# A change to a kernel

A Trainium2 kernel in raw Bass. Each change is traced through the code before it is run; then its result is given, and at the end why.

## The inputs

From the reference program:

~~~python
D_MODEL = 1024
BATCH = 1
SEQ = 1024
DEPTH = 1
DEC_BATCH = 1
DEC_SEQ = 64
PAST_LEN = 256
CHUNK = 64
D_ATTN = D_MODEL // 2
SB_HEADS = 8
SB_HEAD_DIM = D_ATTN // SB_HEADS
SB_BLOCK = 128
D_POOL = D_MODEL - D_ATTN
POOL_WINDOWS = (2, 4, 8, 16)
N_POOL_GROUPS = len(POOL_WINDOWS)
POOL_GROUP = D_POOL // N_POOL_GROUPS
POOL_HIST = max(POOL_WINDOWS) - 1
D_IN = 3 * D_ATTN + D_POOL
N_KEYS = 128
N_EXPERTS = N_KEYS * N_KEYS
PEER_HEADS = 8
PEER_TOPK = 16
PEER_KEY_DIM = 256
KEY_HALF = PEER_KEY_DIM // 2
PEER_BLOCK = 256
EPS = 1e-6
kernel_name = 'hybrid_stickbreak_pool_peer_stream_step'
_drawn_inputs = setup_inputs
def setup_inputs(seed: int = 0) -> dict:
    key = jax.random.key(seed)
    ks = jax.random.split(key, 24)
    n = lambda i, shape: jax.random.normal(ks[i], shape, jnp.float32)
    return {
        'x_prompt': n(0, (BATCH, SEQ, D_MODEL)),
        'x_sample': n(1, (DEC_BATCH, DEC_SEQ, D_MODEL)),
        'cache_k': n(2, (DEPTH, DEC_BATCH, PAST_LEN, SB_HEADS, SB_HEAD_DIM)),
        'cache_v': n(3, (DEPTH, DEC_BATCH, PAST_LEN, SB_HEADS, SB_HEAD_DIM)),
        'state_pool': n(4, (DEPTH, DEC_BATCH, POOL_HIST, D_POOL)),
        'c_prompt': n(5, (BATCH, D_MODEL)),
        'c_sample': n(6, (DEC_BATCH, D_MODEL)),
        'w_ada': n(7, (DEPTH, D_MODEL, 6 * D_MODEL)) * (0.5 * D_MODEL ** -0.5),
        'b_ada': n(8, (DEPTH, 6 * D_MODEL)) * 0.01,
        'g_pre1': 1.0 + 0.05 * n(9, (DEPTH, D_MODEL)),
        'g_post1': 1.0 + 0.05 * n(10, (DEPTH, D_MODEL)),
        'g_pre2': 1.0 + 0.05 * n(11, (DEPTH, D_MODEL)),
        'g_post2': 1.0 + 0.05 * n(12, (DEPTH, D_MODEL)),
        'w_in': n(13, (DEPTH, D_MODEL, D_IN)) * D_MODEL ** -0.5,
        'g_out_a': 1.0 + 0.05 * n(14, (DEPTH, D_ATTN)),
        'g_out_b': 1.0 + 0.05 * n(15, (DEPTH, D_POOL)),
        'w_pool': n(16, (DEPTH, N_POOL_GROUPS, POOL_GROUP, POOL_GROUP)) * POOL_GROUP ** -0.5,
        'pool_scale': 1.0 + 0.1 * n(17, (DEPTH, D_POOL)),
        'w_out': n(18, (DEPTH, D_MODEL, D_MODEL)) * D_MODEL ** -0.5,
        'w_query': n(19, (DEPTH, D_MODEL, PEER_HEADS * PEER_KEY_DIM)) * D_MODEL ** -0.5,
        'sub_keys': n(20, (DEPTH, 2, PEER_HEADS, N_KEYS, KEY_HALF)) * KEY_HALF ** -0.5,
        'u_experts': n(21, (DEPTH, N_EXPERTS, D_MODEL)) * D_MODEL ** -0.5,
        'v_experts': n(22, (DEPTH, N_EXPERTS, D_MODEL)) * D_MODEL ** -0.5,
    }
def setup_inputs(seed=0):
    import zlib
    import numpy as np
    out = dict(_drawn_inputs(seed))
    spreads = {}
    factors = {'cache_k': 3.035, 'g_post2': 4.098}
    for name, (base, spread) in spreads.items():
        noise = np.random.default_rng([zlib.crc32(name.encode()), seed]).standard_normal(out[name].shape)
        drawn = base * np.exp(spread * noise) if base else spread * noise
        out[name] = __import__('jax').numpy.asarray(drawn.astype(out[name].dtype))
    for name, factor in factors.items():
        out[name] = (out[name] * factor).astype(out[name].dtype)
    return out
~~~

## The kernel

This version passes the check below. Parts that the changes do not touch are left out, as marked.

~~~python
from contextlib import ExitStack
import concourse.bass as bass
from concourse import mybir
ALU = mybir.AluOpType
ACT = mybir.ActivationFunctionType
F32 = mybir.dt.float32
U32 = mybir.dt.uint32
AX_X = mybir.AxisListType.X
P = 128
D = 1024
SEQ = 1024
DEC = 64
# ... lines 13 to 26 left out
PH = 8
# ... lines 28 to 41 left out
TILES = [(P * t, P) for t in range(NT)] + [(SEQ, DEC)]
# ... lines 43 to 60 left out
def build(nc, A):
    with ExitStack() as outer:
        def sem(name):
            return outer.enter_context(nc.semaphore(name))
        def dram(name, shape):
            return nc.dram_tensor(name, shape, F32).ap()
        def sbuf(stack, name, shape, dt=F32):
            return stack.enter_context(nc.sbuf_tensor(name, shape, dt))
# ... lines 69 to 79 left out
        with ExitStack() as right:
            with ExitStack() as early:
# ... lines 82 to 87 left out
                S["oT"] = right.enter_context(nc.sbuf_tensor("oT", [P, KC, TOK], F32, side="right"))
                projection(nc, A, S)
            S["aux"] = sbuf(late, "aux", [P, 3 * D])
            S["w_out"] = right.enter_context(nc.sbuf_tensor("w_out_sb", [P, KC, D], F32, side="right"))
# ... lines 92 to 102 left out
            S["find"] = Find(nc, S, late)
            output(nc, A, S)
        experts(nc, A, S)
def modulation(nc, A, S):
# ... lines 107 to 113 left out
    NTILE = len(TILES)
    with ExitStack() as st:
# ... lines 116 to 124 left out
        msq = sb("msq1", [P, NTILE])
        rs = sb("rs1", [P, NTILE])
        tmp = sb("tmp1", [P, NTILE])
# ... lines 128 to 165 left out
        def _(act):
# ... lines 167 to 178 left out
            for t, (_, rows) in enumerate(TILES):
# ... lines 180 to 191 left out
                if t + 2 < NTILE:
# ... lines 193 to 195 left out
        def _(dve):
# ... lines 197 to 219 left out
            for c in range(NCH):
                if c + 1 < NTILE:
# ... lines 222 to 225 left out
                if c < NTILE:
# ... lines 227 to 233 left out
        def _(pe):
# ... lines 235 to 247 left out
            for c in range(NCH):
# ... lines 249 to 254 left out
                if c < NTILE:
                    transposes(c)
def newton(own, nc, mean_sq, y, t):
    own.add(nc.vector.scalar_tensor_tensor(out=t, in0=y, scalar=mean_sq, in1=y, op0=ALU.mult, op1=ALU.mult))
# ... lines 259 to 261 left out
def projection(nc, A, S):
# ... lines 263 to 266 left out
    NTILE = len(TILES)
    jobs = [(kind, f, r) for kind in "kqp" for f in range(FA) for r in range(len(RANGES))]
    jobs += [("v", t, None) for t in range(NTILE)]
# ... lines 270 to 739 left out
class Find:
# ... lines 741 to 785 left out
    def scores(self, pe, n, h):
        nc = self.nc
        pe.wait_ge(self.q_ready, n * PH + (h + 1))
        if not (is_sample(n) and h < 2):
            pe.wait_ge(self.s_read, n * PH + (h - 1))
        for side in range(2):
            last = nc.tensor.matmul(self.ps_s[h % 2][:, side * P:(side + 1) * P], self.qTs[:, side, :],
                                    self.keys[:, 2 * h + side, :], start=True, stop=True, skip_group_check=True)
        last.then_inc(self.s_done, 1)
    def take_q(self, act, n, h):
        nc = self.nc
        act.wait_ge(self.q_done, n * PH + (h + 1))
        if not (is_sample(n) and h == 0):
            act.wait_ge(self.s_done, n * PH + h)
        nc.scalar.activation(self.qTs[:, :, :], self.ps_q[:, 0:2 * P].rearrange("p (k t) -> p k t", k=2), ACT.Copy)\
            .then_inc(self.q_ready, 1)
    def exp_gate(self, act, n, h):
        act.wait_ge(self.gate_ask, n * PH + (h + 1))
        self.nc.scalar.activation(self.gexp[:, :], self.gexp[:, :], ACT.Exp).then_inc(self.gate_exp, 1)
    def top16(self, own, passed, chains):
        nc = self.nc
        def step(ops):
            for op in ops[:-1]:
                own.add(op())
            own.link_apart(ops[-1](), passed)
        step([lambda v=v, src=src: nc.vector.max(v[:, 0:8], src) for v, src, _, _ in chains])
        for v, src, rep, index in chains:
            own.add(nc.vector.max_index(index[:, 0:8], v[:, 0:8], src))
            own.add(nc.vector.match_replace(rep, v[:, 0:8], src, LOWEST))
        own.pass_apart(passed)
        step([lambda v=v, rep=rep: nc.vector.max(v[:, 8:16], rep) for v, _, rep, _ in chains])
        step([lambda v=v, rep=rep, index=index: nc.vector.max_index(index[:, 8:16], v[:, 8:16], rep)
              for v, _, rep, index in chains])
    def search(self, own, dve, passed, n, h):
        nc = self.nc
        s = self.ps_s[h % 2]
        dve.wait_ge(self.s_done, n * PH + (h + 1))
        dve.sem_inc(passed, 1)
        self.top16(own, passed, [(self.v16[:, side, :], s[:, side * P:(side + 1) * P], self.srep[:, side, :],
                                  self.i16[:, side, :]) for side in range(2)])
        dve.sem_inc(self.s_read, 1)
        own.add(nc.vector.tensor_copy(self.i16f[:, :, :], self.i16[:, :, :]))
        own.link_apart(nc.vector.tensor_tensor(self.cand[:, :, :], self.v16[:, 0, :, None].broadcast_to([P, TOPK, TOPK]),
                                               self.v16[:, 1, None, :].broadcast_to([P, TOPK, TOPK]), ALU.add),
                       passed)
        flat = self.cand[:, :, :].rearrange("p a b -> p (a b)")
        self.top16(own, passed, [(self.best[:, :], flat, self.crep[:, :, :].rearrange("p a b -> p (a b)"),
                                  self.sel[:, :])])
        nc.vector.tensor_scalar(self.gexp[:, :], self.best[:, :], self.best[:, 0:1], None, ALU.subtract)\
            .then_inc(self.gate_ask, 1)
        own.add(nc.vector.tensor_scalar(self.selij[:, 0, :], self.sel[:, :], 4, None, ALU.logical_shift_right))
        own.link(nc.vector.tensor_scalar(self.selij[:, 1, :], self.sel[:, :], TOPK - 1, None, ALU.bitwise_and))
        own.link(nc.vector.tensor_copy(self.selijf[:, :, :], self.selij[:, :, :]))
        own.link(nc.vector.tensor_tensor(
            self.onehot[:, :, :], self.selijf[:, :, :].rearrange("p s k -> p (s k)")[:, :, None]
            .broadcast_to([P, 2 * TOPK, TOPK]),
            self.iota[:, None, :].broadcast_to([P, 2 * TOPK, TOPK]), ALU.is_equal))
        for side in range(2):
            at = self.onehot[:, side * TOPK:(side + 1) * TOPK, :]
            own.add(nc.vector.tensor_tensor(at, at, self.i16f[:, side, None, :].broadcast_to([P, TOPK, TOPK]),
                                            ALU.mult))
        own.wait()
        own.link(nc.vector.tensor_reduce(self.picked[:, :, :].rearrange("p s k -> p (s k)"), self.onehot[:, :, :],
                                         AX_X, ALU.add))
        own.link(nc.vector.scalar_tensor_tensor(out=self.idxf[:, :], in0=self.picked[:, 0, :], scalar=float(NKEY),
                                                in1=self.picked[:, 1, :], op0=ALU.mult, op1=ALU.add))
        if is_sample(n):
            for half in range(2):
                p, c = slice(DEC * half, DEC * (half + 1)), slice(width(0) * h, width(0) * (h + 1))
                nc.vector.tensor_copy(self.idx0[p, c], self.idxf[p, :].rearrange("p (k s) -> p k s", s=2)[:, :, half])\
                    .then_inc(self.idx_ready, 1)
        else:
            if not isinstance(n, int) or n > 1:
                dve.wait_ge(self.v_used, slots(n - 1, 0) + TOPK * (h + 1))
            nc.vector.tensor_copy(self.idx[:, TOPK * h:TOPK * (h + 1)], self.idxf[:, :]).then_inc(self.idx_ready, 1)
        dve.wait_ge(self.gate_exp, n * PH + (h + 1))
        own.link(nc.vector.tensor_reduce(self.gsum[:, :], self.gexp[:, :], AX_X, ALU.add))
        own.link(nc.vector.reciprocal(self.gsum[:, :], self.gsum[:, :]))
        if is_sample(n):
            for half in range(2):
                p, c = slice(DEC * half, DEC * (half + 1)), slice(width(0) * h, width(0) * (h + 1))
                own.add(nc.vector.tensor_scalar(
                    self.gate0[p, c], self.gexp[p, :].rearrange("p (k s) -> p k s", s=2)[:, :, half], self.gsum[p, 0:1],
                    None, ALU.mult))
            own.wait()
        else:
            own.link(nc.vector.tensor_scalar(self.gate[:, TOPK * h:TOPK * (h + 1)], self.gexp[:, :], self.gsum[:, 0:1],
                                             None, ALU.mult))
def output(nc, A, S):
    sem = S["sem"]
    const = S["const"]
    eps, ident = const[:, C_EPS:C_EPS + 1], const[:, C_ID:C_ID + P]
    oT, w_out, g1, a2, b2, find = (S[n] for n in ("oT", "w_out", "g1", "a2", "b2", "find"))
    tiles = TILES[-1:] + TILES[:-1]
# ... lines 880 to 886 stand in the diff
        ot = [sb(f"ot{i}", [P, D]) for i in range(2)]
        junk = sb("junk3", [P, D])
        h2 = [sb(f"h2o{i}", [P, D]) for i in range(2)]
        sq = sb("sq3", [P, KC, P])
        msq = sb("msq3", [P, NTILE, 4])
        rs = sb("rs3", [P, NTILE, 4])
        tmp = sb("tmp3", [P, 2])
        ones = sb("ones3", [P, 1])
        ps_a = [st.enter_context(nc.psum_tensor(f"ps_a{i}", [P, 512], F32)) for i in range(2)]
        ps_b = [st.enter_context(nc.psum_tensor(f"ps_b{i}", [P, 512], F32)) for i in range(2)]
        ps_n = st.enter_context(nc.psum_tensor("ps_n", [P, 512], F32))
        ps_tq = st.enter_context(nc.psum_tensor("ps_tq", [P, 512], F32))
        find.banks(ps_tq, ps_tq, [st.enter_context(nc.psum_tensor(f"ps_s3{i}", [P, 512], F32)) for i in range(2)])
        x_full = [sem(f"xo_full{i}") for i in range(NX)]
        ones_set, sq_done, n_done, ab_done, part_done, ab_read = (
            sem(n) for n in ("ones_set", "sq_done3", "n_done", "ab_done", "part_done", "ab_read"))
        ab_root, ab_rs, o_root, x1_root, act_own, dve_own, dve_passed = (
            sem(n) for n in ("ab_root", "ab_rs", "o_root", "x1_root", "act_own3", "dve_own3", "dve_passed3"))
        o_scaled, x1_done, x1_scaled, h2_done = (sem(n) for n in ("o_scaled", "x1_done", "x1_scaled", "h2_done"))
        x1_out = [sem(f"x1_out{i}") for i in range(NX)]
        h2_out = [sem(f"h2_out{i}") for i in range(2)]
        block = st.enter_context(nc.Block())
        def load(eng, t):
            t0, rows = tiles[t]
            src = A["x_p"][t0:t0 + rows, :] if t else A["x_s"][:, :]
            eng.dma_start(xt[t % NX][0:rows, :], src).then_inc(x_full[t % NX], 16)
        @block.sync
        def _(sp):
            for t in range(NX):
                load(sp, t)
            w_v = A["w_query"].rearrange("(k p) n -> p k n", p=P)
            for k in range(KC):
                sp.dma_start(S["w_q"][:, k, :], w_v[:, k, :]).then_inc(S["w_q_full"], 16)
            sp.dma_start(S["keys"][:, :, :], A["keysT"][:, :, :]).then_inc(S["w_q_full"], 16)
            for t, (t0, rows) in enumerate(tiles):
                sp.wait_ge(h2_done, t + 1)
                sp.dma_start(S["x1_d"][t0:t0 + rows, :], xt[t % NX][0:rows, :]).then_inc(x1_out[t % NX], 16)
                sp.dma_start(S["h2_d"][t0:t0 + rows, :], h2[t % 2][0:rows, :]).then_inc(h2_out[t % 2], 16)
                if t + NX < NTILE:
                    sp.wait_ge(x1_out[t % NX], 16 * (t // NX + 1))
                    load(sp, t + NX)
            for b in range(NX):
                sp.wait_ge(x1_out[b], 16 * (NTILE // NX))
            sp.wait_ge(h2_out[0], 16 * 5)
            sp.wait_ge(h2_out[1], 16 * 4)
        @block.scalar
        def _(act):
            act.preload_act_table_set(LOG_EXP)
            own = Chain(act, act_own)
            def squares(t):
                t0, rows = tiles[t]
                if t:
                    act.wait_ge(n_done, t)
                nc.scalar.activation(sq[:, :, 0:rows], oT[:, :, t0:t0 + rows], ACT.Square).then_inc(sq_done, 1)
            def roots(rows, t, cols, src, n, done):
                own.link(nc.scalar.activation(rs[0:rows, t, cols], src, ACT.Ln, scale=1.0 / n, bias=eps[0:rows, :]))
                nc.scalar.activation(rs[0:rows, t, cols], rs[0:rows, t, cols], ACT.Exp, scale=-0.5).then_inc(done, 1)
            def branch_roots(t):
                rows = tiles[t][1]
                act.wait_ge(n_done, t + 1)
                roots(rows, t, slice(0, 2), ps_n[0:rows, 2 * t:2 * t + 2], DA, ab_root)
            def row_root(rows, t, col, src, done):
                cols = slice(col, col + 1)
                own.link(nc.scalar.activation(junk[0:rows, :], src, ACT.Square, accum_out=msq[0:rows, t, cols]))
                roots(rows, t, cols, msq[0:rows, t, cols], D, done)
            squares(0)
            branch_roots(0)
            squares(1)
            def scaled_branch(t):
                rows = tiles[t][1]
                act.wait_ge(ab_rs, t + 1)
                if t >= 2:
                    act.wait_ge(x1_done, t - 1)
                for half in range(2):
                    j = 2 * t + half
                    act.wait_ge(ab_done, j + 1)
                    nc.scalar.activation(ot[t % 2][0:rows, 512 * half:512 * (half + 1)], ps_a[j % 2][0:rows, :],
                                         ACT.Copy, scale=rs[0:rows, t, 0:1]).then_inc(part_done, 1)
                act.wait_ge(ab_read, 2 * (t + 1))
                row_root(rows, t, 2, ot[t % 2][0:rows, :], o_root)
            def residual_root(t):
                act.wait_ge(x1_done, t + 1)
                row_root(tiles[t][1], t, 3, xt[t % NX][0:tiles[t][1], :], x1_root)
            for t in range(NTILE - 1):
                scaled_branch(t)
                if t != 1:
                    residual_root(max(t - 1, 0))
                for h in heads.get(t, [])[1:]:
                    find.take_q(act, 0, h)
                if t == 1:
                    for half in range(2):
                        act.wait_ge(find.h2_tr, half + 1)
                        nc.scalar.activation(
# ... lines 980 to 995 stand in the diff
        def _(dve):
            own = Chain(dve, dve_own)
            nc.vector.memset(ones[:, :], 1.0).then_inc(ones_set, 1)
            def branch_norms(t):
                rows = tiles[t][1]
                r, y = msq[0:rows, t, 0:2], rs[0:rows, t, 0:2]
                x = tmp[0:rows, 0:2]
                dve.wait_ge(ab_root, t + 1)
                own.add(nc.vector.tensor_scalar(r, ps_n[0:rows, 2 * t:2 * t + 2], 1.0 / DA, EPS, ALU.mult, ALU.add))
                own.link(nc.vector.tensor_tensor(x, y, y, ALU.mult))
                own.link(nc.vector.tensor_tensor(x, x, r, ALU.mult))
                own.link(nc.vector.tensor_scalar(x, x, -0.5, 1.5, ALU.mult, ALU.add))
                nc.vector.tensor_tensor(y, y, x, ALU.mult).then_inc(ab_rs, 1)
                dve.wait_ge(ab_rs, t + 1)
            def norm(rows, t, col):
                cols = slice(col, col + 1)
                r = msq[0:rows, t, cols]
                own.link(nc.vector.tensor_scalar(r, r, 1.0 / D, EPS, ALU.mult, ALU.add))
                newton(own, nc, r, rs[0:rows, t, cols], tmp[0:rows, 0:1])
            def product(t):
                rows = tiles[t][1]
                for half in range(2):
                    j = 2 * t + half
                    c = slice(512 * half, 512 * (half + 1))
                    dve.wait_ge(part_done, j + 1)
                    nc.vector.scalar_tensor_tensor(out=ot[t % 2][0:rows, c], in0=ps_b[j % 2][0:rows, :],
                                                   scalar=rs[0:rows, t, 1:2], in1=ot[t % 2][0:rows, c],
                                                   op0=ALU.mult, op1=ALU.add).then_inc(ab_read, 1)
            def residual(t):
                rows = tiles[t][1]
                dve.wait_ge(o_root, t + 1)
                norm(rows, t, 2)
                o = ot[t % 2][0:rows, :]
                nc.vector.scalar_tensor_tensor(out=o, in0=o, scalar=rs[0:rows, t, 2:3],
                                               in1=g1[seq(t)][0:rows, :], op0=ALU.mult, op1=ALU.mult)\
                    .then_inc(o_scaled, 1)
            def second(t):
                rows = tiles[t][1]
                dve.wait_ge(x1_root, t + 1)
                norm(rows, t, 3)
                if t >= 2:
                    dve.wait_ge(h2_out[t % 2], 16 * (t // 2))
                    dve.wait_ge(find.h2_tr, 2)
                nc.vector.scalar_tensor_tensor(out=h2[t % 2][0:rows, :], in0=xt[t % NX][0:rows, :],
                                               scalar=rs[0:rows, t, 3:4], in1=a2[seq(t)][0:rows, :],
                                               op0=ALU.mult, op1=ALU.mult).then_inc(x1_scaled, 1)
            dve.wait_ge(S["prepared"], KC + 6)
            branch_norms(0)
            for t in range(NTILE - 1):
                product(t)
                if t != 1:
                    residual(max(t - 1, 0))
                if t == 0 or t >= 3:
                    second(max(t - 2, 0))
                branch_norms(t + 1)
                for h in heads.get(t, []):
# ... lines 1052 to 1059 stand in the diff
            second(NTILE - 1)
        @block.gpsimd
        def _(pool):
            def residual(t):
                x, rows = xt[t % NX], tiles[t][1]
                pool.wait_ge(x_full[t % NX], 16 * (t // NX + 1))
                pool.wait_ge(o_scaled, t + 1)
                nc.gpsimd.tensor_tensor(x[0:rows, :], x[0:rows, :], ot[t % 2][0:rows, :], ALU.add).then_inc(x1_done, 1)
            def second(t):
                h, rows = h2[t % 2], tiles[t][1]
                pool.wait_ge(x1_scaled, t + 1)
                nc.gpsimd.tensor_tensor(h[0:rows, :], h[0:rows, :], b2[seq(t)][0:rows, :], ALU.add).then_inc(h2_done, 1)
            residual(0)
            second(0)
            for t in range(1, NTILE - 1):
                residual(t)
                if t >= 2:
                    second(t - 1)
            second(NTILE - 2)
            residual(NTILE - 1)
            second(NTILE - 1)
        @block.tensor
        def _(pe):
            pe.wait_ge(S["prepared"], KC + 6)
            pe.wait_ge(ones_set, 1)
            for t, (t0, rows) in enumerate(tiles):
                if t == 2:
                    pe.wait_ge(h2_done, 1)
                    for half in range(2):
                        if half:
                            pe.wait_ge(find.h2T_done, 1)
                        for q in range(4):
                            k = 4 * half + q
                            last = nc.tensor.transpose(ps_tq[:, q * P:q * P + DEC], h2[0][0:DEC, k * P:(k + 1) * P],
                                                       ident[0:DEC, 0:DEC])
                        last.then_inc(find.h2_tr, 1)
                    pe.wait_ge(find.h2T_done, 2)
# ... lines 1097 to 1102 stand in the diff
                for m in range(2):
                    for f in range(FA):
                        last = nc.tensor.matmul(ps_n[0:rows, 2 * t + m:2 * t + m + 1], sq[:, FA * m + f, 0:rows],
                                                ones[:, :], start=(f == 0), stop=(f == FA - 1), skip_group_check=True)
                last.then_inc(n_done, 1)
                for half in range(2):
                    j = 2 * t + half
                    if j >= 2:
                        pe.wait_ge(ab_read, j - 1)
                    for m, bank in enumerate((ps_a[j % 2], ps_b[j % 2])):
                        for f in range(FA):
                            last = nc.tensor.matmul(bank[0:rows, :], oT[:, FA * m + f, t0:t0 + rows],
# ... lines 1115 to 1121 stand in the diff
                    find.queries(pe, 0, h)
                    find.scores(pe, 0, h)
def experts(nc, A, S):
    sem = S["sem"]
    const = S["const"]
    ident = const[:, C_ID:C_ID + P]
    fold, eps = const[:, C_FOLD:C_FOLD + DEC], const[:, C_EPS:C_EPS + 1]
    find = S["find"]
    h2T, idx, idx0, gate, gate0 = find.h2T, find.idx, find.idx0, find.gate, find.gate0
    h2_tr, h2T_done, q_done, idx_ready, v_used = find.h2_tr, find.h2T_done, find.q_done, find.idx_ready, find.v_used
    with ExitStack() as st:
        sb = lambda n, s, d=F32: st.enter_context(nc.sbuf_tensor(n, s, d))
        ps = lambda n, w=512: st.enter_context(nc.psum_tensor(n, [P, w], F32))
        urow = [sb(f"urow{i}", [P, D]) for i in range(RING)]
        vrow = [sb(f"vrow{i}", [P, D]) for i in range(RING)]
        diag = [sb(f"diag{i}", [P, P]) for i in range(DIAGS)]
        h2n = sb("h2n", [P, D])
        x1 = sb("x1e", [P, D])
        ysum = sb("ysum", [P, D])
        y = sb("ye", [P, D])
        gpost = sb("gpost4", [P, D])
        g2 = [sb(f"g2_{i}", [P, D]) for i in range(2)]
        dots = [sb(f"dots{i}", [P, TOPK]) for i in range(2)]
        gelu = [sb(f"gelu{i}", [P, TOPK]) for i in range(2)]
        wgt = [sb(f"wgt{i}", [P, TOPK]) for i in range(2)]
        msq = sb("msq4", [P, 1])
        rs = sb("rs4", [P, 1])
        tmp = sb("tmp4", [P, 1])
        ps_y = st.enter_context(nc.psum_tensor("ps_y", [P, D], F32))
        ps_h = st.enter_context(nc.psum_tensor("ps_h", [P, D], F32))
        ps_t = ps("ps_tr4")
        find.banks(ps_t, ps("ps_q"), [ps(f"ps_s4{i}") for i in range(2)])
        u_full = [sem(f"u_full{i}") for i in range(RING)]
        v_full = [sem(f"v_full{i}") for i in range(RING)]
        (u_used, h2_in, x1_in, g2_in, h2_copied, dots_done, gelu_done, w_ready, diag_ready, y_root, y_free, y_done,
         y_out) = (sem(n) for n in (
             "u_used", "h2_in", "x1_in", "g2_in", "h2_copied", "dots_done", "gelu_done", "w_ready", "diag_ready",
             "y_root", "y_free", "y_done", "y_out"))
        act_own, dve_own = sem("act_own4"), sem("dve_own4")
        pool_passed, dve_passed = sem("pool_passed"), sem("dve_passed")
        block = st.enter_context(nc.Block())
        def filled(n, h, k):
            s = width(n) * h + k
            if is_sample(n):
                return 16 * (s // RING + 1)
            return n * (16 * SLOTS // RING) + 16 * (s // RING + 1 - SLOTS // 2 // RING)
        def run(eng, start, body, end):
            start()
            body(0, True)
            body(1, True)
            with eng.Fori(0, NT - 2) as i:
                body(i + 2, True)
            body(NT, False)
            end()
        @block.sync
        def _(sp):
            def start():
                for half in range(2):
                    sp.dma_start(h2n[DEC * half:DEC * (half + 1), :], S["h2_d"][SEQ:TOK, :]).then_inc(h2_in, 16)
                for i in range(2):
                    sp.dma_start(g2[i][:, :], S["mod_d"][i:i + 1, 5 * D:6 * D].broadcast_to([P, D]))\
                        .then_inc(g2_in, 16)
                sp.dma_start(gpost[:, :], A["rows"][2:3, :].broadcast_to([P, D])).then_inc(g2_in, 16)
            def store(n):
                sp.wait_ge(y_done, n + 1)
                if is_sample(n):
                    sp.dma_start(A["y_s"][:, :], y[0:DEC, :]).then_inc(y_out, 16)
                else:
                    sp.dma_start(A["y_p"][bass.ds(n * P - P, P), :], y[:, :]).then_inc(y_out, 16)
            def body(n, more):
                if more:
                    sp.wait_ge(h2_copied, n * 2 + 2)
                    sp.wait_ge(h2_tr, n * 2 + 2)
                    sp.dma_start(h2n[:, :], S["h2_d"][bass.ds(n * P, P), :]).then_inc(h2_in, 16)
                if is_sample(n):
                    sp.dma_start(x1[0:DEC, :], S["x1_d"][SEQ:TOK, :]).then_inc(x1_in, 16)
                else:
                    store(n - 1)
                    sp.dma_start(x1[:, :], S["x1_d"][bass.ds(n * P - P, P), :]).then_inc(x1_in, 16)
            run(sp, start, body, lambda: store(NT))
            sp.wait_ge(y_out, 16 * (NT + 1))
        @block.gpsimd
        def _(pool):
# ... lines 1205 to 1214 left out
            def body(n, more):
                for h in range(PH):
                    un, uh = (n, h + 1) if h < PH - 1 else (n + 1, 0)
                    ahead = h < PH - 1 or more
                    if ahead:
                        pool.wait_ge(idx_ready, known(un, uh))
                    for k in range(TOPK):
                        if ahead and k < width(un):
# ... lines 1223 to 1232 left out
        def _(act):
# ... lines 1234 to 1272 left out
            def body(n, more):
                for h in range(PH):
# ... lines 1275 to 1279 left out
                    for k in range(width(n)):
# ... lines 1281 to 1290 left out
                        if k == 3 and more:
                            find.take_q(act, n + 1, h)
                        if h == 0 and k == 9:
                            norm(n - 1)
                    if h == 0:
                        if not is_sample(n):
                            find.exp_gate(act, n, PH - 1)
                    elif more:
                        find.exp_gate(act, n + 1, h - 1)
# ... lines 1300 to 1306 left out
        def _(dve):
# ... lines 1308 to 1339 left out
            PER = PH * find.PASS + FINISH
# ... lines 1341 to 1347 left out
            def body(n, more):
                own.base, own.n = (AHEAD if is_sample(n) else n * PER + (AHEAD - find.PASS - FINISH)), 0
                for h in range(PH):
# ... lines 1351 to 1353 left out
                    if h == 0:
                        if not is_sample(n):
                            finish(n - 1)
                            find.search(own, dve, dve_passed, n, PH - 1)
                    elif more:
                        find.search(own, dve, dve_passed, n + 1, h - 1)
                    if h < PH - 1 or more:
                        weights(un, uh)
                if more:
                    assert own.n == (PER - find.PASS - FINISH if is_sample(n) else PER), own.n
            run(dve, start, body, lambda: finish(NT))
        @block.tensor
        def _(pe):
# ... lines 1367 to 1385 left out
            def body(n, more):
                for h in range(PH):
                    if more:
                        if h == 0:
                            transposes(n + 1)
                        find.queries(pe, n + 1, h)
                    if h == 0 and not is_sample(n):
                        pe.wait_ge(y_free, n)
                    for k in range(width(n)):
                        add_row(n, h, k)
                        if k == width(n) // 2 - 1 and more:
                            find.scores(pe, n + 1, h)
# ... lines 1398 to 1448 left out
~~~

## The check

Each version is built for the chip and then run in the instruction-level simulator with its race detector on. The run must end, and the outputs must be finite and agree with the reference within bounds. A version can fail by a data race, a semaphore race, a deadlock, NaN or inf, wrong values, a read of memory that it has not written, or a refusal by the build. The simulator fills memory that was never written with NaN and refuses most reads of bytes that still belong to an earlier tile. The race detector takes semaphore waits and drains, with what follows from them, as order. Queue order serves between TensorE's matmuls and transposes, except in the row-tile case below; on another engine it does not order a compute instruction's write after an earlier compute instruction's read, whatever the distance. It also counts as data races, when nothing orders them, two engines on one PSUM bank and 32-partition quadrant, reads included; two matmuls from different row tiles of one tiling mode into one bank and quadrant; and two Pool instructions in which different Q7 cores both read or both write the same 16 partitions, the cores being counted from each operand's start partition. A wait on an engine's compute instruction covers its earlier compute instructions. Most reads of SBUF or PSUM bytes last written under another tensor's name are refused, padding included.

## Change 1, to the kernel above

~~~diff
--- before.py
+++ after.py
@@ -880,7 +880,7 @@
     NTILE = len(tiles)
     NX = 3
     seq = lambda t: 1 if t == 0 else 0
-    heads = {2: [0], 3: [1, 2], 4: [3], 5: [4], 6: [5], 7: [6], 8: [7]}
+    heads = {2: [0, 1], 3: [2, 3], 4: [4], 5: [5], 6: [6], 7: [7]}
     with ExitStack() as st:
         sb = lambda n, s, d=F32: st.enter_context(nc.sbuf_tensor(n, s, d))
         xt = [sb(f"xo{i}", [P, D]) for i in range(NX)]
@@ -980,16 +980,17 @@
                             find.h2T[:, 4 * half:4 * half + 4, :].rearrange("p k (r t) -> p k r t", r=2),
                             ps_tq[:, :].rearrange("p (k t) -> p k t", k=4)[:, :, None, 0:DEC]
                             .broadcast_to([P, 4, 2, DEC]), ACT.Copy).then_inc(find.h2T_done, 1)
+                ahead = heads.get(t + 1, [])[:1]
+                if t == 1:
+                    find.take_q(act, 0, ahead.pop())
                 branch_roots(t + 1)
-                for h in heads.get(t + 1, [])[:1]:
+                for h in ahead:
                     find.take_q(act, 0, h)
                 if t + 2 < NTILE:
                     squares(t + 2)
                 for h in heads.get(t, []):
                     find.exp_gate(act, 0, h)
             residual_root(NTILE - 2)
-            for h in heads[NTILE - 1]:
-                find.exp_gate(act, 0, h)
             scaled_branch(NTILE - 1)
             residual_root(NTILE - 1)
         @block.vector
@@ -1052,8 +1053,6 @@
                     find.search(own, dve, dve_passed, 0, h)
             residual(NTILE - 2)
             second(NTILE - 3)
-            for h in heads[NTILE - 1]:
-                find.search(own, dve, dve_passed, 0, h)
             second(NTILE - 2)
             product(NTILE - 1)
             residual(NTILE - 1)
@@ -1097,6 +1096,8 @@
                     pe.wait_ge(S["w_q_full"], 16 * (KC + 1))
                 for h in heads.get(t, [])[:1]:
                     find.queries(pe, 0, h)
+                    if h == 0:
+                        find.scores(pe, 0, h)
                 pe.wait_ge(sq_done, t + 1)
                 if t:
                     pe.wait_ge(ab_rs, t)
@@ -1115,7 +1116,7 @@
                                                     w_out[:, FA * m + f, 512 * half:512 * (half + 1)],
                                                     start=(f == 0), stop=(f == FA - 1))
                     last.then_inc(ab_done, 1)
-                    if half == 0:
+                    if half == 0 and t > 2:
                         for h in heads.get(t, [])[:1]:
                             find.scores(pe, 0, h)
                 for h in heads.get(t, [])[1:]:
~~~

### Trace

1. The hunks in order.
 - Hunk 1: `heads` goes from {2:[0],3:[1,2],4:[3],...,8:[7]} to {2:[0,1],3:[2,3],4:[4],5:[5],6:[6],7:[7]}. It drives the order of queries, scores, take_q, search and exp_gate.
 - Hunk 2 (scalar): at t == 1 the take_q of `ahead.pop()` comes before `branch_roots(2)`; the trailing exp_gate loop over `heads[8]` goes.
 - Hunk 3 (vector): the trailing search loop over `heads[8]` goes.
 - Hunk 4 (tensor): scores of head 0 directly after its queries, before the `sq_done` wait.
 - Hunk 5 (tensor): the half == 0 scores of the first head run only for t > 2.

2. Head coverage. The vector loop `for t in range(NTILE - 1)` with NTILE = 9 covers t = 0..7 and searches 0,1 | 2,3 | 4 | 5 | 6 | 7: eight searches in order. exp_gate in the scalar loop covers the same. No `heads[8]` lookup remains in printed lines; `heads.get(8, [])` is empty. Removing the loops therefore loses no search.

3. take_q order on scalar. Iteration t issues `heads.get(t)[1:]`, then the first of `heads.get(t+1)`.
 - t=1: [1:] of nothing; the h2T copies; `ahead` = [0], pop gives 0, take_q(0); branch_roots(2); `ahead` is empty.
 - t=2: scaled_branch(2), residual_root(1), take_q(1), branch_roots(3), take_q(2), squares(4), exp_gate 0 and 1.
 - t=3: take_q(3), branch_roots(4), take_q(4).
 - t=4: take_q(5). t=5: take_q(6). t=6: take_q(7). t=7: `heads.get(8)` is empty.
 Each head occurs once, in order. At t=0, `heads.get(1, [])` is empty and no pop happens.

4. Tensor order. At t=2: transposes half 0, wait h2T_done 1, half 1, wait h2T_done 2, w_q_full, queries(0), scores(0), `sq_done` >= 3, ps_n matmuls, ab matmuls, then queries(1), scores(1). scores(0) waits `q_ready >= 1`, which take_q(0) raises after `q_done >= 1`. Does scalar reach take_q(0) without needing the later tensor work? At t=1 scalar does scaled_branch(1), no residual_root, the h2T copies, then take_q(0). These need ab_done 3..4 and ab_read 4 from tile 1, which precede on the tensor queue. branch_roots(2) needs n_done 3, which comes after scores(0); take_q(0) now stands before it. The old order would have hung; the moved one does not.
 `sq_done >= 3` comes from squares(2), issued by scalar at t=0 after branch_roots(1). Fine.

5. Is h2_done 1 available for that? second(0) on vector runs at t == 0, waiting x1_root 1 from residual_root(0) at scalar t=0. Scalar at t=0: scaled_branch(0), residual_root(0), branch_roots(1), squares(2). Vector t=0: product(0), residual(0), second(0), branch_norms(1). Pool residual(0), second(0). All flow.

6. Tensor t=2 continued. `if t: pe.wait_ge(ab_rs, t)` needs ab_rs 2: branch_norms(1), vector t=0. The ab matmuls j=4 wait ab_read 3, j=5 ab_read 4: product(1), vector t=1. Vector t=1: product(1), no residual, no second, branch_norms(2) waiting ab_root 3 from branch_roots(2), whose n_done 3 follows scores(0). Closed without a cycle.
 Then queries(1): its printed body is absent; it must wait for ps_q to be read. ps_q is ps_tq here, with h2_tr use finished before. take_q(1) is at scalar t=2 after scaled_branch(2) and residual_root(1).

7. Vector t=2: product(2), residual(1), no second (t >= 3), branch_norms(3), search 0, search 1. branch_norms(3) needs ab_root 4, from branch_roots(3) at scalar t=2 after take_q(1). take_q(1) needs q_done 2 (queries(1) on tensor after tile 2's ab matmuls) and `s_done >= 1`, from scores(0). residual_root(1) needs x1_done 2: o_scaled 2 from vector residual(1), before. branch_roots(3) needs n_done 4: tensor t=3.
 Tensor between: scores(1) waits q_ready 2 (take_q(1)); is_sample(0) and h=1 < 2, so no s_read wait. Then t=3: queries(2), with no early scores as h is 2, sq_done 4, ab_rs 3, the ps_n matmuls, n_done 4. squares(3) is issued at scalar t=1 after branch_roots(2). So n_done 4 comes before any search is needed, provided queries(2) needs only q_ready 2.

8. Tensor t=3, half 0: ab_read 5 from product(2), done; then `t > 2` gives scores(2), which waits q_ready 3 and `s_read >= 1`. q_ready 3: take_q(2) at scalar t=2 after branch_roots(3), needing q_done 3 and s_done 2, both past. s_read 1: search(0) at vector t=2 after branch_norms(3), which needs ab_root 4 from branch_roots(3). Its s_done 1 has long been raised; its tail waits `gate_exp >= 1`.
 exp_gate(0) at scalar t=2 follows take_q(2) and squares(4), where squares(4) waits n_done 4. Reached. search(1) needs s_done 2 and gate_exp 2: exp_gate(1) follows. No cycle.

9. Tensor t=3, half 1, then queries(3), scores(3): s_read 2 from search(1), q_ready 4 from take_q(3) at scalar t=3, which follows scaled_branch(3) and residual_root(2). scaled_branch(3) needs x1_done 2, ab_done 7..8, ab_read 8 from product(3), vector t=3 after search(1). ab_done 8 precedes queries(3). residual_root(2) needs x1_done 3 from vector residual(2).
 Vector t=3: product(3), residual(2), second(1) (x1_root 2 from residual_root(1)), branch_norms(4) needing branch_roots(4), n_done 5, tensor t=4.
 Tensor t=4: queries(4), sq_done 5 (squares(4)), ab_rs 4 (branch_norms(3), done), n_done 5. Then half 0, ab_read 7, scores(4): s_read 3, q_ready 5. take_q(4) follows branch_roots(4). search(2) follows branch_norms(4). Flows. search(3) needs s_done 4, given by scores(3) at tensor t=3.

10. t=4..7. At t=5, scores(5) needs s_read 4 (search(3), vector t=3) and q_ready 6 from take_q(5) at scalar t=4. At t=7, scores(7) needs s_read 6 and take_q(7) at scalar t=6. search(7) at vector t=7 follows branch_norms(8), needing n_done 9 from tensor t=8; scores(7) comes at t=7. exp_gate(7) at scalar t=7 after branch_roots(8), ahead of residual_root(7).
 residual_root(7) needs vector residual(7), issued after search(7), which waits gate_exp 8: already issued before. No cycle. Vector second(6), the printed `second(NTILE - 3)`, needs x1_root 7 from residual_root(6) at scalar t=7. Fine.

11. PSUM banks. Scores alternate ps_s[0] and ps_s[1]; scores(0) and scores(1) write first uses. scores(2) into ps_s[0] follows s_read 1, raised after search(0)'s reads. Does `s_read` cover the last max_index? It is a `dve.sem_inc` after `link_apart`, unchanged. queries(0) writes ps_tq: the last scalar reader of ps_tq is the h2T copy, covered by h2T_done 2. scores(0) reads qTs after q_ready 1. take_q(1) rewrites qTs only after s_done 1.
 The keys wait `w_q_full` 16*(KC+1) stands before queries; its `if` condition is out of view, but the call is placed below it, and scores(0) still comes after it.

12. Does ps_n hold an ACT or DVE reader while tensor writes? ps_n writes stay after `ab_rs >= t`, and branch_norms(t) reads end before that. Unaffected. Are the first searches earlier than some initialization? iota and the like are read by Find, previously at vector t=2 as well; search(0) was in iteration 2 before. h2[0] reuse is guarded by h2_tr 2, in second(2) at vector t=4, already met.

13. Chain counts. dve_own uses `own.link` in one Chain; search order relative to norms changes but the counter follows issue order. `passed` likewise. The experts body takes `own.base = AHEAD` with fresh `dve_own4`; sem counts q_ready, s_done, gate_exp all reach 8 at the end as before. idx_ready totals 16 either way. Scalar's own reads: gexp is written by search(1) only after search(0) consumed it, on vector with own.link; exp_gate waits gate_ask.
 search(1) rewriting gexp after search(0)'s gate multiply: search(0) ends with own.wait(). This consecutive pair already occurred as heads 1, 2.

14. The riskiest change is scores(0) before the `sq_done` wait, a cycle if take_q(0) stayed behind branch_roots(2); `find.take_q(act, 0, ahead.pop())` before `branch_roots(t + 1)` closes it. Only the unseen waits of queries remain uncertain. The forecast is a pass.

Verdict before the run: it passes the check (chance of passing: 87 in 100).

### Result

The version passed the check.

## Why change 1 passed

A near version deadlocked:

~~~text
DeadlockException: Deadlock detected!
simulate(): machine quiescent with 23 timeline(s) still parked — deadlock:
  core 0 I-4112: parked on SemWait { wait: SyncWait { sync_type: semaphore, id: 192, ant_name: Some("h2_done"), wait_mode: sem_ge_imm, wait_value: Some(2), wait_reg: None }, receive_overhead_ns: 0 }
  core 0 I-4199: parked on SemWait { wait: SyncWait { sync_type: semaphore, id: 178, ant_name: Some("n_done"), wait_mode: sem_ge_imm, wait_value: Some(3), wait_reg: None }, receive_overhead_ns: 8 }
[cut]
~~~

From that version to this one:

~~~diff
--- before.py
+++ after.py
@@ -981,6 +981,9 @@
                             ps_tq[:, :].rearrange("p (k t) -> p k t", k=4)[:, :, None, 0:DEC]
                             .broadcast_to([P, 4, 2, DEC]), ACT.Copy).then_inc(find.h2T_done, 1)
+                ahead = heads.get(t + 1, [])[:1]
+                if t == 1:
+                    find.take_q(act, 0, ahead.pop())
                 branch_roots(t + 1)
-                for h in heads.get(t + 1, [])[:1]:
+                for h in ahead:
                     find.take_q(act, 0, h)
                 if t + 2 < NTILE:
~~~

The riskiest place is the tensor queue at tile 2. `find.scores(pe, 0, h)` for head 0 now stands before the `ps_n` matmuls, and it waits `q_ready` 1, which only `take_q` of head 0 raises. `n_done` 3 comes after those matmuls, so the scalar queue must issue that `take_q` before `branch_roots(2)`, which waits `n_done` 3.

`find.take_q(act, 0, ahead.pop())` under `if t == 1:` does this. The copy needs `q_done` 1, raised by head 0's queries ahead of the scores, and for head 0 it skips the `s_done` wait. `q_ready` 1 then releases the scores, the `ps_n` matmuls follow, and `branch_roots(2)` passes.

The near version lacks those lines. I-4199 is parked on `n_done` >= 3, which fits `branch_roots(2)` ahead of `take_q`; the tensor engine's wait on `q_ready` is likely among the cut lines. I-4112, on `h2_done` >= 2, fits the sync queue's store of tile 1, held up downstream: second(1) comes only at vector t = 3.

The kernel before the change issued head 0's scores after half 0, past `n_done`, so the later `take_q` was safe there. The deciding rule, in-order queues blocked on each other's semaphores, follows from the code and the message.

On a chip. No chip run of this version is shown, and a pass in the simulator leaves that open.

The trace in hindsight. Step 4 decided it: n_done 3 "comes after scores(0); take_q(0) now stands before it". Its claim that the old order would have hung is what the near run shows. Three statements are false. Step 11 says of the `w_q_full` wait that "its `if` condition is out of view"; line 1097 directly follows `pe.wait_ge(find.h2T_done, 2)` at the same depth, so the condition is the printed `if t == 2:`. Step 12 says "branch_norms(t) reads end before that"; `ab_rs` reaches t in `branch_norms(t - 1)`, and `branch_norms(t)` raises it to t + 1, so the reads that end before the wait are those of `branch_norms(t - 1)`. Step 14 says "Only the unseen waits of queries remain uncertain", yet steps 11 and 13 also lean on unprinted `link_apart`, `Chain` and `AHEAD`. Steps 6, 7 and 11 assume the unprinted body of `queries`. The simulator pass settles these doubts for this program there. Apart from the index in step 12, the head order, semaphore values and tile numbers recount correctly.

To carry over. When a blocking step is moved earlier on one queue, find what raises its semaphore on the other queue and check that nothing before that raise waits on work now behind the moved step.
